# A change to a kernel

A Trainium2 kernel in raw Bass. Each change is traced through the code before it is run; then its result is given, and at the end why.

## The inputs

From the reference program:

~~~python
D_MODEL = 1024
BATCH = 1
SEQ = 2048
DEPTH = 1
DEC_BATCH = 8
DEC_SEQ = 8
PAST_LEN = 8192
PAGE_SIZE = 128
HEAD_DIM = 64
H_A = 8
Q_LORA = 384
KV_LORA = 256
QK_NOPE = 64
QK_ROPE = 32
V_HEAD = 64
H_B = 4
DILATED_PATTERNS = ((128, 1), (512, 4), (2048, 16))
WIN_MAX = 2048
ROT_DIM = HEAD_DIM // 4
H_C = 4
N_MEM = 256
MIX_A = H_A * V_HEAD
MIX_B = H_B * HEAD_DIM
MIX_C = H_C * HEAD_DIM
MIX_WIDTH = MIX_A + MIX_B + MIX_C
ROPE_THETA = 500000.0
EPS = 1e-6
Q_BLOCK = 128
ATT_SCALE = HEAD_DIM ** -0.5
MLA_SCALE = (QK_NOPE + QK_ROPE) ** -0.5
PROJ_SIZES = (Q_LORA, KV_LORA, QK_ROPE, MIX_B, MIX_B, MIX_B, MIX_C, MIX_WIDTH)
D_PROJ = sum(PROJ_SIZES)
SPLIT_POINTS = tuple(int(c) for c in np.cumsum(PROJ_SIZES)[:-1])
kernel_name = 'hymba_mla_dilated_memxattn_decode_step'
_drawn_inputs = setup_inputs
def setup_inputs(seed: int = 0) -> dict:
    key = jax.random.key(seed)
    ks = jax.random.split(key, 21)
    n_pages = PAST_LEN // PAGE_SIZE
    n_used = DEC_BATCH * n_pages
    n_pool = n_used + n_used // 4
    buf_len = min(WIN_MAX, PAST_LEN)
    def normal(k, shape, scale=1.0):
        return jax.random.normal(k, shape, jnp.float32) * scale
    def gain(k, n):
        return 1.0 + normal(k, (DEPTH, n), 0.01)
    page_table = jax.random.permutation(ks[5], n_pool)[:n_used].reshape(DEC_BATCH, n_pages).astype(jnp.int32)
    return {
        'x_prompt': normal(ks[0], (BATCH, SEQ, D_MODEL)),
        'x_sample': normal(ks[1], (DEC_BATCH, DEC_SEQ, D_MODEL)),
        'mem_prompt': normal(ks[2], (BATCH, N_MEM, D_MODEL)),
        'cache_ckv': normal(ks[3], (DEPTH, n_pool, PAGE_SIZE, KV_LORA)),
        'cache_krope': normal(ks[4], (DEPTH, n_pool, PAGE_SIZE, QK_ROPE)),
        'page_table': page_table,
        'cache_win_k': normal(ks[6], (DEPTH, DEC_BATCH, buf_len, H_B, HEAD_DIM)),
        'cache_win_v': normal(ks[7], (DEPTH, DEC_BATCH, buf_len, H_B, HEAD_DIM)),
        'cache_mem_k': normal(ks[8], (DEPTH, DEC_BATCH, N_MEM, H_C, HEAD_DIM)),
        'cache_mem_v': normal(ks[9], (DEPTH, DEC_BATCH, N_MEM, H_C, HEAD_DIM)),
        'norm_in': gain(ks[10], D_MODEL),
        'w_in': normal(ks[11], (DEPTH, D_MODEL, D_PROJ), D_MODEL ** -0.5),
        'q_a_norm': gain(ks[12], Q_LORA),
        'w_uq': normal(ks[13], (DEPTH, Q_LORA, H_A, QK_NOPE + QK_ROPE), Q_LORA ** -0.5),
        'kv_a_norm': gain(ks[14], KV_LORA),
        'w_uk': normal(ks[15], (DEPTH, KV_LORA, H_A, QK_NOPE), KV_LORA ** -0.5),
        'w_uv': normal(ks[16], (DEPTH, KV_LORA, H_A, V_HEAD), KV_LORA ** -0.5),
        'mem_norm': gain(ks[17], D_MODEL),
        'w_mem_kv': normal(ks[18], (DEPTH, D_MODEL, 2 * MIX_C), D_MODEL ** -0.5),
        'w_out': normal(ks[19], (DEPTH, MIX_WIDTH, D_MODEL), MIX_WIDTH ** -0.5),
        'norm_final': 1.0 + normal(ks[20], (D_MODEL,), 0.01),
    }
def setup_inputs(seed=0):
    import zlib
    import numpy as np
    out = dict(_drawn_inputs(seed))
    spreads = {}
    factors = {'cache_ckv': 7.248,
     'cache_krope': 8.0,
     'norm_in': 5.728,
     'q_a_norm': 8.0,
     'kv_a_norm': 5.792,
     'mem_norm': 5.769,
     'norm_final': 5.872}
    for name, (base, spread) in spreads.items():
        noise = np.random.default_rng([zlib.crc32(name.encode()), seed]).standard_normal(out[name].shape)
        drawn = base * np.exp(spread * noise) if base else spread * noise
        out[name] = jnp.asarray(drawn.astype(out[name].dtype))
    for name, factor in factors.items():
        out[name] = (out[name] * factor).astype(out[name].dtype)
    return out
~~~

## The kernel

This version passes the check below. Parts that the changes do not touch are left out, as marked.

~~~python
from collections import namedtuple
from contextlib import ExitStack
import math
import numpy as np
import concourse.bass as bass
from concourse import mybir
F32 = mybir.dt.float32
F32R = mybir.dt.float32r
I32 = mybir.dt.int32
ALU = mybir.AluOpType
ACT = mybir.ActivationFunctionType
AXX = mybir.AxisListType.X
AXY = mybir.AxisListType.XY
P = 128
D = 1024
DK = D // P
SEQ = 2048
NT_PROMPT = SEQ // P
DEC_B, DEC_T = 8, 8
NS = DEC_B * DEC_T
NT = NT_PROMPT + 1
TOK = NT * P
H_A, NOPE, ROPE, VH = 8, 64, 32, 64
QL, KVL = 384, 256
# ... lines 25 to 74 left out
def mm3(pe, out, lhs, rhs, start, stop):
    (lh, ll), (rh, rl) = lhs, rhs
    pe.matmul(out, lh, rh, start=start, stop=False)
    pe.matmul(out, lh, rl, start=False, stop=False)
    return pe.matmul(out, ll, rh, start=False, stop=stop)
def input_projection(nc, io, in_rms, mkT, mv, x_raw, ident, zero, owner, kept):
    RAW = 3
    with ExitStack() as stack:
# ... lines 83 to 129 left out
        rows_used, x_high, x_low = b.sem("rows_used"), b.sem("x_high"), b.sem("x_low")
# ... lines 131 to 446 left out
class Host:
    CH, CW = 512, 256
# ... lines 449 to 463 left out
class LatentWeights:
    CH = 512
# ... lines 466 to 488 left out
def prompt_windows_and_memory(nc, io, mkT, mv, x_raw, projected, ahead, host, owner):
    REC = 256 + 2 * H_B
    NBUF, NREC, NPROBS, PART = 4, 6, 3, SEQ // 4
# ... lines 492 to 521 left out
    with ExitStack() as stack:
# ... lines 523 to 565 left out
        def sync(sp):
# ... lines 567 to 573 left out
            def load_ahead(w):
# ... lines 575 to 577 left out
                elif 5 <= w < 5 + SEQ // PART:
                    for dst, f in ((qT, FB_QB), (kT, FB_KB)):
                        part = slice((w - 5) * PART, (w - 4) * PART)
# ... lines 581 to 615 left out
        def gpsimd(pool):
# ... lines 617 to 620 left out
            def split_ahead(step):
# ... lines 622 to 639 left out
                elif step < 6 + 2 * ahead.QK:
                    k, low = divmod(step - 6, 2)
                    for gs, ns in ahead.QPARTS:
                        raw, by = ahead.wq_raw[:, :, k, ns], "p g (h n) -> p (g h) n"
                        high, rest = (part[:, k, gs, :].rearrange(by, n=ns.stop - ns.start) for part in (ahead.wq_hi, ahead.wq_lo))
# ... lines 645 to 670 left out
        def tensor(pe, product):
            def score(g):
# ... lines 673 to 685 left out
                for h in range(H_B):
                    rows = slice(HD * (h % 2), HD * (h % 2) + HD)
                    if seg == "mem":
                        x, at = (x_early, w) if w < DK else (x_late, w - DK)
                        mine, keys = x[rows, h // 2, at * P:(at + 1) * P], mkT[rows, h // 2, :]
                    elif seg == "d1":
                        mine, keys = qT[rows, h // 2, w * P:(w + 1) * P], kT[rows, h // 2, (w - n + 1) * P:(w + 1) * P]
                    else:
                        s = staged_at[g] % 2
                        mine, keys = q_tile[rows, s, h // 2, :], k_tile[rows, s, h // 2, (2 - n) * P:]
# ... lines 696 to 748 left out
        def scalar(act):
            def exponentials(g):
                n, u = blocks_of(g), g % 2
                low, total = stats(g)
# ... lines 753 to 773 left out
        def vector(dve):
            def keep_scores(g):
                seg, w = SLOTS[g]
                n, u = blocks_of(g), g % 2
                low, _ = stats(g)
# ... lines 779 to 785 left out
                add = zero.broadcast_to([P, 2 * P]) if seg == "mem" else mask[:]
# ... lines 787 to 841 left out
class PromptState:
    CH = 512
# ... lines 844 to 852 left out
        cols = slice(c * self.CH, (c + 1) * self.CH)
# ... lines 854 to 857 left out
        cols = slice(c * self.CH, (c + 1) * self.CH)
        sp.dma_start(io["mla_qn"].rearrange("(g p) t -> p g t", p=P)[:, :, cols], self.q_nope[:]).then_inc(self.qn_stored, 16)
def prompt_latent_projections(nc, io, prompt, sample, ahead, host, owner):
    CH = 512
# ... lines 862 to 873 left out
    with ExitStack() as stack:
# ... lines 875 to 1040 left out
        def tensor(pe):
            def side_step(what, k):
# ... lines 1043 to 1057 left out
                elif what == "score":
                    pe.wait_ge(latent_kept, 2)
                    pe.wait_ge(q_rotated, 4)
                    for s in range(DEC_B):
                        mine = slice(s * DEC_T, (s + 1) * DEC_T)
# ... lines 1063 to 1240 left out
def prompt_latent_attention(nc, io, prompt, sample, host, owner):
    QB = 2
    CW = QB * P
    CH = 512
# ... lines 1245 to 1255 left out
    PAIRS = [i + 1 for m, i in UNITS]
# ... lines 1257 to 1312 left out
    with ExitStack() as stack:
# ... lines 1314 to 1338 left out
        LOWS = NR // 2
# ... lines 1340 to 1491 left out
        def tensor(pe):
            def score(k):
# ... lines 1494 to 1505 left out
                mine, cols = slice(j * P, (j + 1) * P), slice(c * CH, c * CH + n)
# ... lines 1507 to 1620 left out
        def vector(dve):
            def keep_scores(n):
# ... lines 1623 to 1629 left out
                add = mask[:, CH - wide:] if last else zero.broadcast_to([P, CH])
                low = bias[:, at:at + 1] if chunks(i, j) == 1 else lowest[:, at % LOWS, c:c + 1]
# ... lines 1632 to 1700 left out
        self.mix = host.buf[:, SEQ:SEQ + D]
# ... lines 1702 to 1708 left out
        self.x_high, self.x_low, self.gained, self.w_high, self.mix_stored = (b.sem(n) for n in ("x_high", "x_low", "gained", "w_high", "mix_stored"))
def sample_attention(nc, io, sample, late, host, ahead, stack, memory, owner):
# ... lines 1711 to 1714 left out
    NPAIR, PER_SAMPLE = NP // 2, NG // 2
    Q = H_A * DEC_T
    W = H_B * DEC_T
# ... lines 1718 to 1723 left out
    HALF = M // 2
    PG = GK // PAGE
    CB = KVL // UNIT
    LAST = DEC_B - 1
# ... lines 1728 to 1745 left out
    part = b.sb("part", [P, NPAIR])
    swap = b.sb("swap", [P, P])
    other = b.sb("other", [P, 2, DEC_B])
    low, den, share = (b.sb(n, [P, DEC_B]) for n in ("low", "den", "share"))
# ... lines 1750 to 1879 left out
    def gpsimd(pool):
# ... lines 1881 to 1905 left out
        mix = io["mix"][new, :].rearrange("(b t) c -> t b c", t=DEC_T)
# ... lines 1907 to 1935 left out
    def lanes_of(k, c, r):
        tiles = REST_TILES if k else WIN_TILES
        return (restT if k else winT)[:, c, r * tiles * Q:(r + 1) * tiles * Q].rearrange("p (m k) -> p m k", k=Q)
# ... lines 1939 to 2132 left out
    def scalar(act, output):
        def keep_keys(s, k):
            for c in range(2):
# ... lines 2136 to 2138 left out
                act.activation(lanes_of(k, c, 0), turned_of(k, c, 0), ACT.Copy).then_inc(win_kept_act, 1)
        def keep_probs(n):
# ... lines 2141 to 2143 left out
            act.activation(pT[:].rearrange("p h j q -> p h (j q)"), p_turned[:], ACT.Copy).then_inc(pT_kept, 1)
        def exponentials(n):
# ... lines 2146 to 2149 left out
            act.activation(probs[:].rearrange("p j (r k) -> p r j k", r=4), scores[:, :, 0:2 * P].rearrange("p r (j k) -> p r j k", k=UNIT), ACT.Exp,
                           bias=nb[:, s, g + 1:g + 2], scale=MLA_SCALE, accum_out=part[:, n:n + 1]).then_inc(exp_done, 1)
            act.activation(shrink[:, n:n + 1], nb[:, s, g:g + 1], ACT.Exp, bias=nb[:, s, g + 1:g + 2], scale=-1.0).then_inc(shrunk, 1)
        def exponentials_of_rows(s, k):
            act.wait_ge(win_biased, 2 * s + k + 1)
            row = probs_win[:].rearrange("p j k -> p (j k)")[:, 0:REST if k else 512]
            act.activation(row, row, ACT.Exp, bias=nb_win[:, k, s:s + 1], scale=ATT_SCALE, accum_out=total_win[:, k, s:s + 1]).then_inc(win_exp_done, 1)
        def keep_rows_probs(s, k):
# ... lines 2158 to 2160 left out
            act.activation(pT_win[:, k, :, :].rearrange("p j (h q) -> p h j q", h=2), by_block[:, :, 0:HALF, :], ACT.Copy).then_inc(win_pT_kept, 1)
        def scale_rows(some):
            act.wait_ge(win_link, WIN_LINKS)
            for s in some:
                act.activation(acc_win[0:W, 0, s, 0:KVL], acc_win[0:W, 0, s, 0:KVL], ACT.Copy, scale=w_win[:, 0, s:s + 1]).then_inc(win_act, 1)
                act.activation(acc_win[MEM, 1, s, 0:KVL], acc_win[MEM, 1, s, 0:KVL], ACT.Copy, scale=mem_inv[MEM, s:s + 1]).then_inc(mem_scaled, 1)
        for n in range(NPAIR):
# ... lines 2168 to 2173 left out
            if n == LEFT + 1:
                act.wait_ge(win_link, 5)
                act.activation(w_win[:], w_win[:], ACT.Exp, scale=-1.0).then_inc(win_exp, 1)
            if n == LEFT + 2:
                act.wait_ge(fin_link, 3)
                act.activation(fall[:, :, 0:LAST], fall[:, :, 0:LAST], ACT.Exp, scale=-1.0).then_inc(fin_exp, 1)
# ... lines 2180 to 2194 left out
        act.activation(fall[:, :, LAST], fall[:, :, LAST], ACT.Exp, scale=-1.0).then_inc(fin_exp, 1)
# ... lines 2196 to 2198 left out
    def vector(dve, output):
# ... lines 2200 to 2202 left out
        def turn_keys(l, k):
# ... lines 2204 to 2211 left out
            if k < 2:
                some = slice(k * HALF, (k + 1) * HALF)
                dve.transpose(turned[l // 2 % 2][:, l % 2, some, :].rearrange("p m c -> p (m c)"), page_at(l)[:, some, :].rearrange("p m c -> p (m c)")).then_inc(k_turned, 1)
# ... lines 2215 to 2230 left out
        def keep_keys(s, k):
            for c in range(2):
# ... lines 2233 to 2235 left out
                dve.tensor_copy(lanes_of(k, c, 1), turned_of(k, c, 1)).then_inc(win_kept_dve, 1)
        def accumulate(n):
# ... lines 2238 to 2243 left out
            dve.scalar_tensor_tensor(acc[:, s, :], acc[:, s, :], shrink[:, n:n + 1], outs[:, 0:KVL], ALU.mult, ALU.add).then_inc(acc_done, 1)
# ... lines 2245 to 2258 left out
        def window_mask():
            dve.wait_ge(ways_log, 1)
            dve.scalar_tensor_tensor(ways_mask[:], ways, 1.0 / ATT_SCALE, ways_mask[:], ALU.mult, ALU.add).then_inc(ways_link, 1)
# ... lines 2262 to 2273 left out
        def past_falls(some, across, k):
# ... lines 2275 to 2279 left out
            dve.tensor_tensor(fall[:, 0, some], nb[:, some, PER_SAMPLE], low[:, some], ALU.subtract).then_inc(fin_link, 1)
            dve.tensor_tensor(fall[:, 1, some], across[:, 0, some], low[:, some], ALU.subtract).then_inc(fin_link, 1)
        def past_shares(some, across, k):
            at = k * PAST_LINKS
            dve.wait_ge(fin_exp, k + 1)
            dve.tensor_tensor(z[:, 0, some], fall[:, 0, some], total[:, some], ALU.mult).then_inc(fin_link, 1)
# ... lines 2286 to 2290 left out
            dve.tensor_tensor(shared[:, some, :], ident2[:].rearrange("p (o q) -> p o q", o=1).broadcast_to([P, count, Q]),
                              share[:, some].rearrange("p (s o) -> p s o", o=1).broadcast_to([P, count, Q]), ALU.mult).then_inc(fin_link, 1)
        def window_falls():
# ... lines 2294 to 2298 left out
            for k, ap in enumerate((first, second, rest)):
                dve.tensor_tensor(w_win[:, k, :], ap, low_win[:], ALU.subtract).then_inc(win_link, 1)
# ... lines 2301 to 2310 left out
        def combine(s):
            mine = acc_win[0:W, 0, s, 0:KVL]
# ... lines 2313 to 2315 left out
            dve.scalar_tensor_tensor(mine, acc_win[0:W, 1, s, 0:KVL], w_win[:, 2, s:s + 1], mine, ALU.mult, ALU.add).then_inc(win_dve, 1)
# ... lines 2317 to 2383 left out
def output_projection(nc, io, in_rms, late, host, samples, stack, owner):
    b = Buffers(nc, stack, "fin", owner=owner)
    fresh = b.sb("combined", [P, 4, 2, 4, 512], F32R)
    wg_hi, wg_lo = (b.sb(n, [P, DK - 1, D], F32R) for n in ("wg_hi", "wg_lo"))
    gain, ident = late.gain, host.ident
    f_gain = b.sb("f_gain", [P, D])
# ... lines 2390 to 2392 left out
    gated = b.sb("gated", [P, D])[:]
    block_rows = [b.sb(f"blocks{i}", [P, D])[:] for i in range(2)]
    shares = b.sb("shares", [P, 3, 2 * H_B])
    ss, v, sq, r = (b.sb(n, [P, NT + 1]) for n in ("ss", "v", "sq", "r"))
    table = b.sb("table", [P, 1])
    mix = late.mix
    x_raws = [late.x, host.page[:, D:].rearrange("p (k t) -> p k t", t=P)]
    x_raw_of = lambda t: x_raws[0 if t % 2 else 1]
    OWN = slice(MIX_A, MIX_A + 256)
    LAST = NT - 1
    ORDER = [*range(14), LAST, 14, 15]
    NEW_AT = ORDER.index(LAST)
    PAIRS = NT_PROMPT // 2
    HALVES = [slice(0, D // 2), slice(D // 2, D)]
    gate = b.ps("gate", [P, 2, 2, 512])
    prod = b.ps("prod", [P, 4, 512])
    ring = [gate[:, i // 2, i % 2, :] for i in range(4)] + [prod[:, i, :] for i in range(4)]
    bank_of = lambda p, i: ring[(7 * p + i) % 8]
    tokens_of = [(late.x_hi[:], late.x_lo[:]), (x_hi[:], x_lo[:])]
    quarter = [late.ckv[:, i, :, :].rearrange("p m c -> p (m c)") for i in range(4)]
    Q11, Q12, Q21, Q22 = range(4)
# ... lines 2414 to 2420 left out
    W_FROM = {B11: Q11, B21: Q21, B22: Q22, T3: Q12, T1: Q11, T2: Q22, T4: Q21}
# ... lines 2422 to 2428 left out
    RAW_IN = (Q12, Q22)
    pair_raw = [quarter[q].rearrange("p (i b c x) -> p i b c x", i=2, b=4, c=2) for q in RAW_IN]
    sums = [host.page[:, i * 512:(i + 1) * 512].rearrange("p (b x) -> p b x", b=4) for i in range(4)]
    S1, S3, S2, S4 = range(4)
    new_raw = host.page[:, 0:512].rearrange("p (b c x) -> p b c x", b=2, c=2)
    new_sum = host.page[:, 512:768].rearrange("p (b x) -> p b x", b=2)
    new_parts = [x_hi[:, 0:4, :], x_hi[:, 4:8, :], x_lo[:, 0:4, :]]
    NEW, LOW = slice(0, NS), slice(NS, 2 * NS)
    fold = pats[:].rearrange("p k n -> p (k n)")[NEW, :]
    new_rows = mix
    rows = [quarter[q].rearrange("p (i n) -> p i n", i=2) for q in (Q11, Q21)]
    u2, u3 = (block_rows[0][:, i * 512:(i + 1) * 512] for i in range(2))
    first_kept = pats[:].rearrange("p k n -> p (k n)")
    junk = block_rows[1]
    consts, w_high, w_low = b.sem("consts"), b.sem("w_high"), b.sem("w_low")
    x_loaded = [b.sem(f"x_loaded{i}") for i in range(2)]
    mix_loaded, x_high, x_low = (b.sem(n) for n in ("mix_loaded", "x_high", "x_low"))
    pats_loaded, pats_scaled, pats_added = (b.sem(n) for n in ("pats_loaded", "pats_scaled", "pats_added"))
    gate_done, silu_done, gated_done, blocks_turned = (b.sem(n) for n in ("gate_done", "silu_done", "gated_done", "blocks_turned"))
    blocks_stored = [b.sem(f"blocks_stored{i}") for i in range(2)]
# ... lines 2449 to 2451 left out
    new_loaded, new_summed, new_high, new_low, new_rows_loaded, new_done, new_folded, new_whole = (
        b.sem(n) for n in ("new_loaded", "new_summed", "new_high", "new_low", "new_rows_loaded", "new_done", "new_folded", "new_whole"))
    raw_loaded = [b.sem(f"raw_loaded{i}") for i in range(2)]
    sums_made, op_high, op_low, prod_done, kept_first, bank_read, rows_added = (
        b.sem(n) for n in ("sums_made", "op_high", "op_low", "prod_done", "kept_first", "bank_read", "rows_added"))
    rows_loaded = [b.sem(f"rows_loaded{i}") for i in range(2)]
    rows_stored = [b.sem(f"rows_stored{i}") for i in range(2)]
    new_stored = b.sem("new_stored")
    squared, meansq, root, inverted, normed = (b.sem(n) for n in ("squared", "meansq", "root", "inverted", "normed"))
    mix_count = lambda t: 48 * (t + 1) - (32 if t >= NEW_AT else 0)
    merged_before = lambda t: t - (1 if t > NEW_AT else 0)
    turned_tokens = lambda n: io["mT"][n * P:(n + 1) * P, :]
    stores_of = lambda t: 32 if t == NEW_AT else 64
    stored_until = lambda t: sum(stores_of(i) for i in range(t % 2, t + 1, 2))
    w_at = {c: i + 1 for i, c in enumerate(W_ORDER)}
    def gate_weights(k, cols):
        return (wg_hi[:, k - 1, cols], wg_lo[:, k - 1, cols]) if k else (late.wg_hi[:, cols], late.wg_lo[:, cols])
    def by_token_block(part, blocks=4):
        return part[:, :, 0:blocks * UNIT].rearrange("p j (b t) -> p b j t", t=UNIT)
# ... lines 2471 to 2476 left out
    def load_patterns(sp, t):
        n = ORDER[t]
# ... lines 2479 to 2483 left out
        for k, name in enumerate(("pat16", "pat4")):
            sp.dma_start(pats[:, k, :], io[name][at, 0:256]).then_inc(pats_loaded, 16)
        sp.dma_start(shares[:].rearrange("p g c -> p (g c)"), io["shares"][at, :]).then_inc(pats_loaded, 16)
    def load_mix(sp, t):
        n = ORDER[t]
        at = slice(n * P, (n + 1) * P)
        if t:
            sp.wait_ge(gated_done, t)
        if n == LAST:
            sp.wait_ge(late.mix_stored, 16)
            sp.dma_start(mix[:], io["mix"][at, :]).then_inc(mix_loaded, 16)
            return
        sp.dma_start(mix[:, OWN], io["pat1"][at, :]).then_inc(mix_loaded, 16)
        for cols in (slice(0, OWN.start), slice(OWN.stop, D)):
            sp.dma_start(mix[:, cols], io["mix"][at, cols]).then_inc(mix_loaded, 16)
    def load_x(sp, t):
        n = ORDER[t]
        sp.dma_start(x_raw_of(t), io["xT"].rearrange("(k p) t -> p k t", p=P)[:, :, n * P:(n + 1) * P]).then_inc(x_loaded[t % 2], 16)
    def load_second(sp):
        sp.wait_ge(late.x_low, 1)
# ... lines 2504 to 2508 left out
    def sync(sp):
        def load_quarter(i):
# ... lines 2511 to 2515 left out
            for q in range(4):
                sp.dma_start(by_k(quarter[i])[UNIT * q:UNIT * q + UNIT, :, :], src[q][:, :, HALVES[d]]).then_inc(quarter_loaded[i], 16)
        def store_blocks(t):
            sp.wait_ge(blocks_turned, t + 1)
            dst = turned_tokens(ORDER[t]).rearrange("(f i) (b x) -> b i f x", f=4, b=4)
            for q in range(NS // UNIT if t == NEW_AT else 4):
                sp.dma_start(dst[q], block_rows[t % 2][UNIT * q:UNIT * q + UNIT, :].rearrange("i (f x) -> i f x", f=4)).then_inc(blocks_stored[t % 2], 16)
        def load_pair(p):
# ... lines 2524 to 2528 left out
            for t in (ORDER.index(2 * p), ORDER.index(2 * p + 1)):
                sp.wait_ge(blocks_stored[t % 2], stored_until(t))
            sp.dma_start(quarter[RAW_IN[p % 2]].rearrange("p (i x) -> p i x", i=2),
# ... lines 2532 to 2538 left out
        def store_tile(p, i, done, cols=slice(0, D)):
# ... lines 2540 to 2544 left out
        for t in range(1, NT):
            if t + 2 < NT:
                sp.wait_ge(x_low, t)
                load_x(sp, t + 2)
            load_patterns(sp, t)
            if t == NT - 1:
                sp.wait_ge(x_low, NT - 2)
                sp.wait_ge(blocks_stored[NEW_AT % 2], stored_until(NEW_AT))
# ... lines 2553 to 2558 left out
            if t == 4:
                sp.dma_start(f_gain[:], io["final_gain"].rearrange("(o n) -> o n", o=1).broadcast_to([P, D])).then_inc(consts, 16)
        load_pair(1)
        sp.wait_ge(gated_done, NT)
        sp.dma_start(new_rows[NEW, :], io["x"][LAST * P:LAST * P + NS, :]).then_inc(new_rows_loaded, 16)
# ... lines 2564 to 2567 left out
        sp.dma_start(io["y_out"][LAST * P:LAST * P + NS, :], new_rows[NEW, :]).then_inc(new_stored, 16)
# ... lines 2569 to 2577 left out
        for c, cols in enumerate(HALVES):
            store_tile(end, 0, 2 * PAIRS + 1 + c, cols).then_inc(rows_stored[end % 2], 16)
        sp.wait_ge(new_stored, 16)
        for i in range(2):
            mine = len(range(i, PAIRS, 2))
            sp.wait_ge(rows_stored[i], 32 * mine + (16 if i == end % 2 else 0))
    def gpsimd(pool):
        def merge(t):
# ... lines 2586 to 2588 left out
            for k, mine in ((1, pats[:, 0, :]), (2, pats[:, 1, :]), (0, mix[:, OWN])):
                if k == 0:
                    pool.wait_ge(mix_loaded, mix_count(t))
                pool.tensor_tensor(by_head(mine), by_head(mine), shares[:, k, 0:H_B].rearrange("p (h o) -> p h o", o=1).broadcast_to([P, H_B, HD]),
                                   ALU.mult).then_inc(pats_scaled, 1)
            pool.wait_ge(pats_scaled, m * 3 + 3)
            pool.tensor_tensor(mix[:, OWN], mix[:, OWN], pats[:, 0, :], ALU.add).then_inc(pats_added, 1)
            pool.wait_ge(pats_added, m * 2 + 1)
            pool.tensor_tensor(mix[:, OWN], mix[:, OWN], pats[:, 1, :], ALU.add).then_inc(pats_added, 1)
        def make_sums(p):
# ... lines 2599 to 2601 left out
            else:
                pool.wait_ge(x_low, NT - 1)
                pool.wait_ge(new_low, 3)
            (a1, a2), (b1, b2) = ([pair_raw[p % 2][:, i, :, c, :] for c in range(2)] for i in range(2))
            pool.tensor_tensor(sums[S1], b1, b2, ALU.add).then_inc(sums_made, 1)
            pool.tensor_tensor(sums[S3], b1, a1, ALU.subtract).then_inc(sums_made, 1)
            pool.wait_ge(sums_made, 4 * p + 1)
            pool.tensor_tensor(sums[S2], sums[S1], a1, ALU.subtract).then_inc(sums_made, 1)
            pool.wait_ge(sums_made, 4 * p + 3)
            pool.tensor_tensor(sums[S4], a2, sums[S2], ALU.subtract).then_inc(sums_made, 1)
        def add_rows(p):
            mine = rows[p % 2]
            pool.wait_ge(rows_loaded[p % 2], 16 * (p // 2 + 1))
            pool.wait_ge(bank_read, READS * p + 2)
            for reads, i, cols, term in ((2, 1, HALVES[0], u3), (3, 1, HALVES[1], u3), (4, 0, HALVES[1], u2), (5, 0, HALVES[0], first_kept)):
                if reads > 2:
                    pool.wait_ge(bank_read, READS * p + reads)
                pool.tensor_tensor(mine[:, i, cols], mine[:, i, cols], term, ALU.add).then_inc(rows_added, 1)
        merge(0)
        samples.store_heads(pool)
        for t in range(1, NT):
            if t != NEW_AT:
# ... lines 2624 to 2629 left out
    def split_high(act, c):
        if c in (T1, T2, T4):
            act.wait_ge(gate_done, 2 * NT)
# ... lines 2633 to 2637 left out
        act.activation(w_parts[c][0], by_k(quarter[W_FROM[c]]), ACT.Copy).then_inc(part_high, 1)
    def split_low(dve, c):
        dve.wait_ge(part_high, w_at[c])
        high, low = w_parts[c]
        dve.tensor_tensor(low, by_k(quarter[W_FROM[c]]), high.bitcast(F32), ALU.subtract).then_inc(part_low, 1)
    def scalar(act):
        def split_x(t):
            act.wait_ge(x_loaded[t % 2], (t + 1) // 2 * 16)
            if t >= 2:
                act.wait_ge(gate_done, 2 * (t - 1))
            act.activation(tokens_of[t % 2][0], x_raw_of(t), ACT.Copy).then_inc(x_high, 1)
        def gates(t):
            for c in range(2):
                act.wait_ge(gate_done, 2 * t + c + 1)
                act.wait_ge(blocks_turned, t)
                act.activation(gated[:, HALVES[c]], gate[:, t % 2, c, :], ACT.Silu, scale=in_rms[:, ORDER[t]:ORDER[t] + 1]).then_inc(silu_done, 1)
        def operand(p, i):
            if SUMS_OF[i]:
                act.wait_ge(sums_made, 4 * p + SUMS_OF[i])
            act.wait_ge(raw_loaded[p % 2], 16 * (p // 2 + 1))
            if p:
                act.wait_ge(prod_done, 7 * (p - 1) + i + 1)
            else:
                act.wait_ge(gate_done, 2 * NT)
                if i == 6:
                    act.wait_ge(new_done, 2)
            act.activation(by_token_block(operands[i][0]), by_feature_block(source_of(p, i)), ACT.Copy).then_inc(op_high, 1)
        def new_operands():
            act.wait_ge(new_loaded, 16)
            act.wait_ge(gate_done, 2 * (NT - 1))
            for i, src in enumerate((new_raw[:, :, 0, :], new_raw[:, :, 1, :], new_sum)):
                if i == 2:
                    act.wait_ge(new_summed, 1)
                act.activation(by_token_block(new_parts[i], 2), by_feature_block(src), ACT.Copy).then_inc(new_high, 1)
        def fold_new(c):
            act.wait_ge(new_done, c + 1)
            act.wait_ge(gated_done, NT)
            if c:
                act.wait_ge(new_whole, 2 * c)
            act.activation(fold, prod[LOW, 2 + c, :], ACT.Copy).then_inc(new_folded, 1)
        def square(j, src, lanes=slice(0, P), col=None):
            col = j if col is None else col
            if col:
                act.wait_ge(squared, col)
            act.activation(junk[lanes, 0:src.shape[-1]], src, ACT.Square, accum_out=ss[lanes, col:col + 1]).then_inc(squared, 1)
        def roots(j, lanes=slice(0, P)):
            act.wait_ge(meansq, j + 1)
            act.activation(sq[lanes, j:j + 1], v[lanes, j:j + 1], ACT.Sqrt).then_inc(root, 1)
        def keep_first(p):
            act.wait_ge(prod_done, 7 * p + 1)
            if p:
                act.wait_ge(rows_added, ADDS * p)
            act.activation(first_kept, bank_of(p, 0), ACT.Copy).then_inc(kept_first, 1)
        split_x(1)
        samples.wait_all_used(act)
        early = {2: B11, 4: B21, 5: B22, 7: T3}
        for t in range(NT):
            if t + 2 < NT:
                split_x(t + 2)
            gates(t)
            if t == NT - 2:
# ... lines 2699 to 2706 left out
        operand(0, 3)
        operand(0, 4)
        split_high(act, T4)
        operand(0, 5)
# ... lines 2711 to 2726 stand in the diff
            if last:
                act.wait_ge(rows_added, ADDS * p + 4)
                square(2 + 2 * p, rows[p % 2][:, 0, HALVES[0]])
                roots(1 + 2 * p)
                act.wait_ge(bank_read, READS * p + 7)
                square(2 + 2 * p, rows[p % 2][:, 0, HALVES[1]], col=3 + 2 * p)
                roots(2 + 2 * p)
            else:
# ... lines 2735 to 2738 left out
                square(2 + 2 * p, rows[p % 2][:, 0, :])
                keep_first(p + 1)
                roots(1 + 2 * p)
                roots(2 + 2 * p)
    def vector(dve):
        def split_x(t):
            dve.wait_ge(x_high, t)
            high, low = tokens_of[t % 2]
            dve.tensor_tensor(low, x_raw_of(t), high.bitcast(F32), ALU.subtract).then_inc(x_low, 1)
        def gates(t):
            dve.wait_ge(silu_done, 2 * t + 2)
            dve.wait_ge(mix_loaded, mix_count(t))
            if t != NEW_AT:
                dve.wait_ge(pats_added, 2 * merged_before(t) + 2)
            dve.tensor_tensor(gated, gated, mix[:], ALU.mult).then_inc(gated_done, 1)
            dve.wait_ge(gated_done, t + 1)
            if t >= 2:
                dve.wait_ge(blocks_stored[t % 2], stored_until(t - 2))
            dve.transpose(block_rows[t % 2], gated).then_inc(blocks_turned, 1)
        def combine(dst, plus, minus, *waits):
            for i in waits:
                dve.wait_ge(quarter_loaded[i], QUARTERS[i])
            dve.tensor_tensor(quarter[dst], quarter[plus], quarter[minus], ALU.subtract).then_inc(combined, 1)
        def operand(p, i):
            dve.wait_ge(op_high, 7 * p + i + 1)
            high, low = operands[i]
            dve.tensor_tensor(by_token_block(low), by_feature_block(source_of(p, i)), by_token_block(high).bitcast(F32), ALU.subtract).then_inc(op_low, 1)
        def sum_new():
            dve.wait_ge(new_loaded, 16)
            dve.tensor_tensor(new_sum, new_raw[:, :, 0, :], new_raw[:, :, 1, :], ALU.add).then_inc(new_summed, 1)
        def new_operands():
            for i, src in enumerate((new_raw[:, :, 0, :], new_raw[:, :, 1, :], new_sum)):
                dve.wait_ge(new_high, i + 1)
                part = new_parts[i]
                dve.tensor_tensor(part[:, :, LOW].rearrange("p j (b t) -> p b j t", t=UNIT), by_feature_block(src),
                                  by_token_block(part, 2).bitcast(F32), ALU.subtract).then_inc(new_low, 1)
        def add_new(c):
            mine = new_rows[NEW, HALVES[c]]
            if c == 0:
                dve.wait_ge(new_rows_loaded, 16)
            dve.wait_ge(new_done, c + 1)
            dve.tensor_tensor(mine, mine, prod[NEW, 2 + c, :], ALU.add).then_inc(new_whole, 1)
            dve.wait_ge(new_folded, c + 1)
            dve.wait_ge(new_whole, 2 * c + 1)
            dve.tensor_tensor(mine, mine, fold, ALU.add).then_inc(new_whole, 1)
        def means(j, squares, lanes=slice(0, P)):
            dve.wait_ge(squared, squares)
            dve.tensor_scalar(v[lanes, j:j + 1], ss[lanes, j:j + 1], 1.0 / D, EPS, ALU.mult, ALU.add).then_inc(meansq, 1)
        def scale(j, mine, lanes=slice(0, P), parts=(slice(0, D),)):
            dve.wait_ge(root, j + 1)
            dve.reciprocal(r[lanes, j:j + 1], sq[lanes, j:j + 1]).then_inc(inverted, 1)
            dve.wait_ge(inverted, j + 1)
            for cols in parts:
                dve.scalar_tensor_tensor(mine[:, cols], mine[:, cols], r[lanes, j:j + 1], f_gain[lanes, cols], ALU.mult, ALU.mult).then_inc(normed, 1)
        def middle_sums(p):
# ... lines 2794 to 2797 left out
            else:
                dve.wait_ge(blocks_stored[0], stored_until(NT - 1))
            dve.tensor_tensor(u2, first_kept, bank_of(p, 2), ALU.add).then_inc(bank_read, 1)
            dve.wait_ge(bank_read, READS * p + 1)
            dve.tensor_tensor(u3, u2, bank_of(p, 1), ALU.add).then_inc(bank_read, 1)
        def add_bank(p, at, i, cols, adds=0):
            mine = rows[p % 2][:, i, cols]
# ... lines 2805 to 2807 left out
            dve.tensor_tensor(mine, mine, bank_of(p, at), ALU.add).then_inc(bank_read, 1)
        split_x(1)
        for t in range(NT):
            if t + 2 < NT:
                split_x(t + 2)
            if t == NT - 1:
# ... lines 2814 to 2819 left out
            if t == 5:
                split_low(dve, B22)
                combine(Q11, Q12, Q11, Q12)
            if t == 6:
                dve.wait_ge(combined, 1)
                combine(Q12, Q12, Q22)
# ... lines 2826 to 2832 left out
            if t == NT - 2:
# ... lines 2834 to 2841 left out
        gates(NT - 1)
        operand(0, 4)
        split_low(dve, T4)
        operand(0, 5)
        add_new(0)
# ... lines 2847 to 2854 stand in the diff
            middle_sums(p)
            if more:
                operand(p + 1, 0)
            dve.wait_ge(rows_loaded[p % 2], 16 * (p // 2 + 1))
            add_bank(p, 3, 1, HALVES[1])
# ... lines 2860 to 2865 stand in the diff
            else:
                means(j, j + 1)
            add_bank(p, 6, 0, HALVES[1], adds=3)
# ... lines 2869 to 2874 stand in the diff
                scale(j + 1, rows[p % 2][:, 0, :])
            else:
                scale(j, rows[p % 2][:, 1, :])
                dve.wait_ge(squared, j + 3)
                dve.tensor_tensor(ss[:, j + 1:j + 2], ss[:, j + 1:j + 2], ss[:, j + 2:j + 3], ALU.add).then_inc(combined, 1)
                dve.wait_ge(combined, 5)
                means(j + 1, j + 3)
                scale(j + 1, rows[p % 2][:, 0, :], parts=HALVES)
    def tensor(pe):
        def gates(t):
            pe.wait_ge(x_low, t)
            high, low = tokens_of[t % 2]
            for c in range(2):
                if t >= 2:
                    pe.wait_ge(silu_done, 2 * (t - 2) + c + 1)
                for k in range(DK):
                    mm = mm3(pe, gate[:, t % 2, c, :], (high[:, k, :], low[:, k, :]), gate_weights(k, HALVES[c]), k == 0, k == DK - 1)
                mm.then_inc(gate_done, 1)
        def new_tokens():
            pe.wait_ge(new_low, 3)
            pe.wait_ge(part_low, w_at[T3])
            for c, terms in enumerate((((0, B11), (1, B21)), ((2, B22), (0, T3)))):
                for at, (i, w) in enumerate(terms):
                    for j in range(4):
                        for part in range(2):
                            mm = pe.matmul(prod[:, 2 + c, :], new_parts[i][:, j, :], w_parts[w][part][:, j, :],
                                           start=at + j + part == 0, stop=at == 1 and j == 3 and part == 1)
                mm.then_inc(new_done, 1)
        READ_BEFORE = [0, 0, 2, 1, 4, 5, 6]
        def product(p, i):
            w = PRODUCTS[i]
            pe.wait_ge(op_low, 7 * p + i + 1)
            if p == 0:
                pe.wait_ge(part_low, w_at[w])
                if i == 0:
                    pe.wait_ge(silu_done, 2 * NT)
                if i == 6:
                    pe.wait_ge(new_whole, 4)
            elif i == 0 and p >= 2:
                pe.wait_ge(bank_read, READS * (p - 1))
            elif i == 1:
                pe.wait_ge(kept_first, p)
            elif i > 1:
                pe.wait_ge(bank_read, READS * (p - 1) + READ_BEFORE[i])
            high, low = operands[i]
            for j in range(4):
                mm = mm3(pe, bank_of(p, i), (high[:, j, :], low[:, j, :]), (w_parts[w][0][:, j, :], w_parts[w][1][:, j, :]), j == 0, j == 3)
            mm.then_inc(prod_done, 1)
        for t in range(1, NT):
# ... lines 2924 to 2928 left out
    def first_table(act):
        act.activation(table[:], in_rms[:, 0:1], ACT.Silu)
    def first_high(act, j):
# ... lines 2932 to 2934 left out
        act.activation(wg_hi[:, j - 1, :], late.raw[j], ACT.Copy, scale=gain[:, j:j + 1]).then_inc(w_high, 1)
    def first_low(dve, j):
# ... lines 2937 to 2939 left out
        dve.scalar_tensor_tensor(wg_lo[:, j - 1, :], late.raw[j], gain[:, j:j + 1], wg_hi[:, j - 1, :].bitcast(F32),
                                 ALU.mult, ALU.subtract).then_inc(w_low, 1)
    def first_gates(pe, k):
        if k:
            pe.wait_ge(w_low, k)
        else:
            pe.wait_ge(late.x_low, 1)
            pe.wait_ge(late.w_low, 1)
        for c in range(2):
            mm = mm3(pe, gate[:, 0, c, :], (late.x_hi[:, k, :], late.x_lo[:, k, :]), gate_weights(k, HALVES[c]), k == 0, k == DK - 1)
# ... lines 2950 to 2952 left out
SCRATCH = {"q_lat": (DEC_B * UNIT, KVL // UNIT * H_A * DEC_T), "featT": (FB_N * P, TOK), "mix": (TOK, D), "mT": (TOK, D), "pat16": (SEQ, 264), "pat4": (SEQ, 264),
           "pat1": (SEQ, 256), "shares": (SEQ, 6 * H_B),
           "mla_qn": (H_A * NOPE, SEQ), "mla_qr": (H_A * 2 * ROPE, SEQ), "mla_k": (H_A * NOPE, SEQ)}
def program(nc, io):
    with ExitStack() as stack:
        keep = b = Buffers(nc, stack, "keep")
        projecting, early = (Buffers(nc, stack, n, owner=SemaphoreList([])) for n in ("projecting", "early"))
        kept = b.sb("in_rms", [P, NT + 1])
        in_rms = kept[:, 0:NT]
        host_stack, sample_stack, ahead_stack = (stack.enter_context(ExitStack()) for _ in range(3))
        with ExitStack() as memory_stack:
# ... lines 2964 to 2970 left out
            projected = input_projection(nc, io, in_rms, mkT, mv, x_raw, ident, kept[:, NT:], projecting, early)
            host = Host(top, kept[:, NT:], ident)
# ... lines 2973 to 3040 left out
    mult = np.zeros((DEC_T, len(rows)), np.float32)
# ... lines 3042 to 3052 left out
    mult = window_multiplicity()
# ... lines 3054 to 3114 left out
~~~

## The check

Each version is built for the chip and then run in the instruction-level simulator with its race detector on. The run must end, and the outputs must be finite and agree with the reference within bounds. A version can fail by a data race, a semaphore race, a deadlock, NaN or inf, wrong values, a read of memory that it has not written, or a refusal by the build. The simulator fills memory that was never written with NaN and refuses most reads of bytes that still belong to an earlier tile.

## Change 1, to the kernel above

~~~diff
--- before.py
+++ after.py
@@ -2711,16 +2711,17 @@
         fold_new(0)
         fold_new(1)
         operand(0, 6)
-        act.wait_ge(new_whole, 4)
-        act.wait_ge(blocks_stored[1], stored_until(NT - 2))
-        square(0, new_rows[NEW, :], NEW)
         keep_first(0)
-        roots(0, NEW)
         for p in range(PAIRS):
             last = p + 1 == PAIRS
             if not last:
                 for i in range(3):
                     operand(p + 1, i)
+            if p == 0:
+                act.wait_ge(new_whole, 4)
+                act.wait_ge(blocks_stored[1], stored_until(NT - 2))
+                square(0, new_rows[NEW, :], NEW)
+                roots(0, NEW)
             act.wait_ge(bank_read, READS * p + 6)
             act.wait_ge(rows_added, ADDS * p + 2)
             square(1 + 2 * p, rows[p % 2][:, 1, :])
@@ -2847,8 +2848,6 @@
         add_new(1)
         operand(0, 6)
         dve.wait_ge(consts, 16)
-        means(0, 1, NEW)
-        scale(0, new_rows[NEW, :], NEW)
         for p in range(PAIRS):
             more = p + 1 < PAIRS
             j = 1 + 2 * p
@@ -2860,6 +2859,8 @@
             add_bank(p, 3, 0, HALVES[1])
             add_bank(p, 4, 0, HALVES[0])
             add_bank(p, 5, 1, HALVES[0], adds=1)
+            if p == 0:
+                means(0, 1, NEW)
             if more:
                 operand(p + 1, 1)
                 operand(p + 1, 2)
@@ -2869,6 +2870,8 @@
             if more:
                 for i in range(3, 7):
                     operand(p + 1, i)
+                if p == 0:
+                    scale(0, new_rows[NEW, :], NEW)
                 means(j, j + 1)
                 means(j + 1, j + 2)
                 scale(j, rows[p % 2][:, 1, :])
~~~

### Trace

1. The hunks in order.
 - Hunk 1, scalar: `act.wait_ge(new_whole, 4)`, the `blocks_stored[1]` wait, `square(0, new_rows[NEW, :], NEW)` and `roots(0, NEW)` move from around `keep_first(0)` into the p == 0 trip, after `operand(1, 0..2)`. `keep_first(0)` now follows `operand(0, 6)` directly. Touched: `first_kept`, `fold` (both in `pats`), `junk`, `ss`, `v`, `sq`, `new_rows`; semaphores `new_whole`, `blocks_stored`, `squared`, `meansq`, `root`.
 - Hunk 2, vector: `means(0, 1, NEW)` and `scale(0, ...)` leave the place before the loop.
 - Hunk 3, vector: `means(0, 1, NEW)` goes after `add_bank(p, 5, 1, ...)` when p == 0.
 - Hunk 4, vector: `scale(0, ...)` goes after `operand(1, 3..6)`, before `means(1, 2)`.

2. Hunk 1, the waits that moved. The removed block held `new_whole >= 4` and `blocks_stored[1] >= stored_until(NT - 2)` ahead of two ACT instructions: `square(0)` and `keep_first(0)`. Both waits still precede `square(0)` in its new place. `square(0)` reads `new_rows[NEW, :]`, complete at `new_whole` 4, and writes `junk`, which is `block_rows[1]`, guarded by the store count. It is the first square, with col 0 and no `squared` wait. Its inputs and scratch remain covered.

3. Hunk 1, `keep_first(0)` without those waits. For p = 0 it runs `act.wait_ge(prod_done, 1)` and then `act.activation(first_kept, bank_of(p, 0), ACT.Copy)`. Bank: `ring[0]`, that is `gate[:, 0, 0, :]`. Destination: `first_kept = pats[:].rearrange("p k n -> p (k n)")`, all 128 partitions, 512 columns. Another name covers the same bytes: `fold = pats[:].rearrange("p k n -> p (k n)")[NEW, :]`, partitions 0 to 63, the same 512 columns. The question is who still uses `fold` when `keep_first(0)` may write.

4. Users of `fold`, by hand.
 - ACT `fold_new(0)`: waits `new_done` 1 and `gated_done` NT, writes `fold`, `new_folded` becomes 1.
 - DVE `add_new(0)`: adds `prod[NEW, 2, :]` (`new_whole` 1), waits `new_folded` 1 and `new_whole` 1, reads `fold` (`new_whole` 2).
 - ACT `fold_new(1)`: waits `new_whole` 2, writes `fold` again, `new_folded` becomes 2.
 - DVE `add_new(1)`: adds `prod[NEW, 3, :]` (`new_whole` 3), waits `new_folded` 2 and `new_whole` 3, then `dve.tensor_tensor(mine, mine, fold, ALU.add)` (`new_whole` 4).
 The last read of `fold` is therefore announced by `new_whole` 4. Before the change ACT waited for exactly that value ahead of `keep_first(0)`.

5. Does another path order that read before `keep_first(0)`? After `fold_new(1)`, ACT runs `operand(0, 6)`. Its waits are `sums_made` up to `SUMS_OF[6]`, `raw_loaded[0]` 16, `gate_done` 2 * NT and `new_done` 2.
 - `new_done` 2 comes from PE `new_tokens`, ahead of any add.
 - `sums_made` comes from Pool `make_sums(0)`; its printed waits for the operands are `x_low`, `new_low` and its own count, and none of them counts an add. Lines 2599 to 2601 are left out; the other arm of that `else` is among them.
 - `raw_loaded[0]` for pair 0 comes from a DMA. The printed `load_pair(1)` already precedes the load of `new_rows` on SP, and `add_new(0)` needs that load, so an earlier pair load cannot depend on `new_whole`.

6. The remaining candidate is `prod_done` 1. It comes from `product(0, 0)`, which waits for `op_low` 1, `part_low` and, for i == 0, `silu_done` 2 * NT. The `new_whole` 4 wait in `product` sits under `if i == 6`, six products later on PE. `op_low` 1 comes from DVE `operand(0, 0)`; on DVE `operand(0, 4)` and `operand(0, 5)` are already ahead of `add_new(0)`, so no operand wait of index 0 is after the adds. The Trainium skill says matmuls complete in program order, so `prod_done` 1 says nothing about product 6.

7. No wait thus lies between DVE's second read of `fold` and ACT's write of `first_kept` on partitions 0 to 63. DVE and ACT are independent instruction streams that synchronise only through semaphores (the Trainium skill, the architecture page). After `fold_new(1)` ACT needs only `operand(0, 6)` and then writes. DVE meanwhile has the `new_folded` 2 wait and one add. If ACT is early, `new_rows` takes in the product's values; if late, the numbers happen to be right. The pair is unordered on any timing, so a race detector that goes by ordering sees it.

8. Hunk 1, deadlock on ACT. `roots(0)` waits `meansq` 1 from DVE `means(0)`, which waits `squared` 1 from `square(0)`, issued just ahead. DVE reaches `means(0)` after `middle_sums(0)` (needs `kept_first`, now earlier), `operand(1, 0)` (needs `op_high` 8, issued by ACT before the square) and `add_bank` 3, 4, 5. None of those printed instructions needs `roots(0)`. `product(0, 6)` needs `new_whole` 4 from DVE `add_new(1)`, which ACT does not block after `fold_new(1)`. No cycle shows here.

9. Hunks 2 to 4, counts. `means(0)` still gives `meansq` 1 ahead of `means(1)`, and `scale(0)` still gives `inverted` 1 and `normed` 1 ahead of `scale(1)`. `square(1)` waits `squared` 1, then `means(1, 2)` waits 2. Those numbers agree. DVE `operand(1, 3..6)` needs ACT to issue them; lines 2735 to 2738 of scalar are left out.

10. SP order. `normed` 1 now comes after `add_bank` of pair 0, and `add_bank` needs `rows_loaded[0]`. If SP loaded rows only after waiting for the new-token store, that would be a cycle; lines 2564 to 2567 are left out, so this is not decided. Either way the access in step 7 is reached earlier: `keep_first(0)` needs none of it.

11. PSUM. `product(1, 0)` uses `ring[7]`, `prod[:, 3, :]`, with no bank wait of its own at p = 1. PE issues it after `product(0, 6)`, whose `new_whole` 4 wait covers both adds. This closes.

12. Weighing. The certain fault is the unordered pair on `pats`: the DVE read of `fold` in `add_new(1)` and the ACT write of `first_kept` in `keep_first(0)`. It is met before the loop and before any possible stall on the left-out SP lines. The forecast is a data race in SBUF, with wrong values as its possible consequence.

Verdict before the run: it fails with a data race (chance of passing: 4 in 100).

### Result

The version failed with a data race.

~~~text
RaceCondition: Single-core race (core 0)
WRITE(fin_pats) without proper synchronization with prior op WRITE(fin_pats) which is Activation instruction #1178, but this WRITE is only synchronized with Activation instructions through #1177.
Prior Instruction I-23696 : ACT Activation wait:S[fin_new_whole]>=2 out=[dt.float32@fin_pats_set:[[512, 64], [1, 512]]] in=[dt.float32@fin_prod_set+132608:[[2048, 64], [1, 512]], 0, 1, 0] func=ActivationFunctionType.Copy  update:S[fin_new_folded]++1
Current Instruction I-23703 : ACT Activation wait:S[fin_prod_done]>=1 out=[dt.float32@fin_pats_set:[[512, 128], [1, 512]]] in=[dt.float32@fin_gate_set:[[2048, 128], [1, 512]], 0, 1, 0] func=ActivationFunctionType.Copy  update:S[fin_kept_first]++1
~~~

## Why change 1 failed

Another version passed the same check. Against the failing version (the hunks that bear on the fault; 7 others are left out):

~~~diff
--- before.py
+++ after.py
@@ -2457,6 +2459,7 @@
     rows_loaded = [b.sem(f"rows_loaded{i}") for i in range(2)]
     rows_stored = [b.sem(f"rows_stored{i}") for i in range(2)]
     new_stored = b.sem("new_stored")
+    GATE_FOLDS = 2
     squared, meansq, root, inverted, normed = (b.sem(n) for n in ("squared", "meansq", "root", "inverted", "normed"))
     mix_count = lambda t: 48 * (t + 1) - (32 if t >= NEW_AT else 0)
     merged_before = lambda t: t - (1 if t > NEW_AT else 0)
@@ -2687,6 +2694,8 @@
             act.wait_ge(prod_done, 7 * p + 1)
             if p:
                 act.wait_ge(rows_added, ADDS * p)
+            else:
+                act.wait_ge(new_whole, GATE_FOLDS + 4)
             act.activation(first_kept, bank_of(p, 0), ACT.Copy).then_inc(kept_first, 1)
         split_x(1)
         samples.wait_all_used(act)
@@ -2779,8 +2797,8 @@
                 dve.wait_ge(new_rows_loaded, 16)
             dve.wait_ge(new_done, c + 1)
             dve.tensor_tensor(mine, mine, prod[NEW, 2 + c, :], ALU.add).then_inc(new_whole, 1)
-            dve.wait_ge(new_folded, c + 1)
-            dve.wait_ge(new_whole, 2 * c + 1)
+            dve.wait_ge(new_folded, GATE_FOLDS + c + 1)
+            dve.wait_ge(new_whole, GATE_FOLDS + 2 * c + 1)
             dve.tensor_tensor(mine, mine, fold, ALU.add).then_inc(new_whole, 1)
         def means(j, squares, lanes=slice(0, P)):
             dve.wait_ge(squared, squares)
~~~

`fold` and `first_kept` are two names for `pats`: `fold` on partitions 0 to 63, `first_kept` on all 128. The change took `act.wait_ge(new_whole, 4)` from in front of `keep_first(0)`. I-23696 is `fold_new(1)`, which waits `new_whole` 2; I-23703 is `keep_first(0)`, which waits only `prod_done` 1. `new_whole` 2 likely proves `fold_new(0)` done, since `add_new(0)` waits `new_folded` 1; that fits "only synchronized with Activation instructions through #1177". `new_whole` 4 would prove `fold_new(1)` done, because `add_new(1)` waits `new_folded` 2 before its last add. Rule, from the message: on ACT a write needs synchronization with the prior write of the same bytes, even when ACT itself made that write.

The repair adds `act.wait_ge(new_whole, GATE_FOLDS + 4)` in `keep_first` for p = 0. The offset `GATE_FOLDS` (2), which `add_new`'s waits also carry, points to two earlier increments in hunks that are not shown; with the four from `add_new`, that is again the last add, a cure.

The message's pair is ACT against ACT; the Trainium skill calls ScalarE's queue strict FIFO, which does not settle it. The same missing wait also leaves DVE's last read of `fold` unordered against ACT's write, and the skill calls unsynced cross-engine access a real hazard, so on a chip the values could come out wrong (not run).

The trace in hindsight. Steps 4 to 7 decided it: `new_whole` 4 announces that `fold` is free, and no other path reaches `keep_first(0)`. The trace named DVE's read against ACT's write; the message names ACT's `fold_new(1)` write against `keep_first(0)`'s write, an earlier pair with the same missing wait, which the trace did not list. Step 5 on `make_sums`, step 8 on the bank adds and step 9 on DVE's later operands leaned on left-out lines. Step 10's doubt about SP stays open: the failing run reports only the race, and the printed hunks of the passing version show neither where its `scale(0)` stands nor SP's lines.

To carry over. When a wait moves together with the instruction it seems to serve, check the next instruction on that engine for a buffer aliased under another name, including against that engine's own earlier write.
